# A change to a kernel

A Trainium2 kernel in raw Bass. Each change is traced through the code before it is run; then its result is given, and at the end why.

## The inputs

From the reference program:

~~~python
D_MODEL = 2048
BATCH = 1
SEQ = 1024
DEPTH = 1
GRID_W = 64
CTX_LEN = 256
D_MIX = D_MODEL
DIFF_HEADS = 8
DIFF_HEAD_DIM = 64
DIFF_V_DIM = 2 * DIFF_HEAD_DIM
ATT_W = DIFF_HEADS * DIFF_V_DIM
CONV_W = D_MIX - ATT_W
CONV_K = 31
Q_BLOCK = 128
ROPE_BASE = 10000.0
EPS = 1e-6
Q0 = 0
K0 = Q0 + DIFF_HEADS * 2 * DIFF_HEAD_DIM
V0 = K0 + DIFF_HEADS * 2 * DIFF_HEAD_DIM
GA0 = V0 + ATT_W
U0 = GA0 + ATT_W
GC0 = U0 + 2 * CONV_W
IN_W = GC0 + CONV_W
kernel_name = "hybrid_diffattn_conformer_dit_layer"
_drawn_inputs = setup_inputs
def setup_inputs(seed: int = 0) -> dict:
    key = jax.random.key(seed)
    ks = jax.random.split(key, 24)
    f32 = jnp.float32
    nrm = lambda k, s, sc: (jax.random.normal(k, s, f32) * sc)
    d = DIFF_HEAD_DIM
    return {
        "x": nrm(ks[0], (BATCH, SEQ, D_MODEL), 1.0),
        "c": nrm(ks[1], (BATCH, D_MODEL), 1.0),
        "ctx": nrm(ks[2], (BATCH, CTX_LEN, D_MODEL), 1.0),
        "c_ctx": nrm(ks[3], (D_MODEL,), 1.0),
        "w_ada": nrm(ks[4], (DEPTH, D_MODEL, 3 * D_MODEL), 0.5 * D_MODEL ** -0.5),
        "b_ada": nrm(ks[5], (DEPTH, 3 * D_MODEL), 0.02),
        "norm_g": 1.0 + nrm(ks[6], (DEPTH, D_MODEL), 0.02),
        "w_in": nrm(ks[7], (DEPTH, D_MODEL, IN_W), D_MODEL ** -0.5),
        "q_norm_g": 1.0 + nrm(ks[8], (DEPTH, d), 0.02),
        "k_norm_g": 1.0 + nrm(ks[9], (DEPTH, d), 0.02),
        "lam_q1": nrm(ks[10], (DEPTH, d), 0.1),
        "lam_k1": nrm(ks[11], (DEPTH, d), 0.1),
        "lam_q2": nrm(ks[12], (DEPTH, d), 0.1),
        "lam_k2": nrm(ks[13], (DEPTH, d), 0.1),
        "sub_norm_g": 1.0 + nrm(ks[14], (DEPTH, DIFF_V_DIM), 0.02),
        "conv_w": nrm(ks[15], (DEPTH, CONV_K, CONV_W), CONV_K ** -0.5),
        "conv_b": nrm(ks[16], (DEPTH, CONV_W), 0.02),
        "conv_ln_g": 1.0 + nrm(ks[17], (DEPTH, CONV_W), 0.02),
        "conv_ln_b": nrm(ks[18], (DEPTH, CONV_W), 0.02),
        "w_out": nrm(ks[19], (DEPTH, D_MIX, D_MODEL), D_MIX ** -0.5),
    }
def setup_inputs(seed=0):
    import zlib
    import numpy as np
    out = dict(_drawn_inputs(seed))
    spreads = {}
    factors = {'ctx': 3.704,
     'b_ada': 4.06,
     'norm_g': 8.0,
     'q_norm_g': 8.0,
     'k_norm_g': 8.0,
     'lam_q1': 64.0,
     'lam_k1': 5.545,
     'lam_q2': 64.0,
     'lam_k2': 49.32,
     'sub_norm_g': 30.56,
     'conv_b': 24.275,
     'conv_ln_g': 34.859,
     'conv_ln_b': 35.274}
    for name, (base, spread) in spreads.items():
        noise = np.random.default_rng([zlib.crc32(name.encode()), seed]).standard_normal(out[name].shape)
        drawn = base * np.exp(spread * noise) if base else spread * noise
        out[name] = __import__('jax').numpy.asarray(drawn.astype(out[name].dtype))
    for name, factor in factors.items():
        out[name] = (out[name] * factor).astype(out[name].dtype)
    return out
~~~

## The kernel

This version passes the check below. Parts that the changes do not touch are left out, as marked.

~~~python
from contextlib import ExitStack
import math
from types import SimpleNamespace
import numpy as np
import concourse.bass as bass
from concourse import mybir
F32 = mybir.dt.float32
F32R = mybir.dt.float32r
ALU = mybir.AluOpType
ACT = mybir.ActivationFunctionType
AXX = mybir.AxisListType.X
P = 128
D = 2048
JT = D // P
T = 1024
TC = 256
TT = T // P
HEADS = 8
DH = 64
# ... lines 20 to 29 left out
CH = 4
JC = JT // CH
KEYS = TC + T
# ... lines 33 to 35 left out
BANK = 512
# ... lines 37 to 58 left out
def build(nc, t):
    with ExitStack() as ctx:
        sem_names = []
        def sem(name):
            sem_names.append(name)
            return ctx.enter_context(nc.semaphore(name))
        base = (nc.sbuf_base + 31) // 32 * 32
        limit = nc.sbuf_usable_end // 32 * 32
        class Region:
            def __init__(self, start):
                self.at = start
            def take(self, name, cols, dtype=F32):
                h = nc.alloc_sbuf_tensor_at(name, [P, cols], dtype, offset=self.at)
                self.at += (cols * 4 + 31) // 32 * 32
                assert self.at <= limit, (name, self.at, limit)
                return h
# ... lines 75 to 77 left out
        def bank(b, n=1):
            return psum[:, b * BANK:(b + n) * BANK]
        ctx_kv_d = nc.dram_tensor("ctx_kv", [(N_U - N_VC) * P, TC], F32, kind="Internal").ap()
        proj_d = nc.dram_tensor("proj", [(N_END - N_GA) * P, T], F32, kind="Internal").ap()
        gate_d = nc.dram_tensor("gate_row", [1, D], F32, kind="Internal").ap()
# ... lines 83 to 98 left out
        projections(nc, t, sem, Region, base, bank, ctx_kv_d, proj_d, gate_d, load_k, load_q)
        attention(nc, t, sem, Region, base, bank, ctx_kv_d, proj_d, o_all, p0_sum, raw, load_k, load_q)
        output(nc, t, sem, Region, base, bank, proj_d, gate_d, o_all, p0_sum)
def projections(nc, t, sem, Region, base, bank, ctx_kv_d, proj_d, gate_d, load_k, load_q):
    r = Region(base)
    h_hi = r.take("h_hi", JT * T, F32R)[:].rearrange("p (j t) -> p j t", j=JT)
    lo_at = r.at
    h_lo = r.take("h_lo", JT * T, F32R)[:].rearrange("p (j t) -> p j t", j=JT)
    w_raw = r.take("w_raw", JT * P)[:].rearrange("p (c j n) -> p c j n", c=CH, n=P)
    w_hi = r.take("w_hi", JT * P, F32R)[:].rearrange("p (c j n) -> p c j n", c=CH, n=P)
    w_lo = r.take("w_lo", JT * P, F32R)[:].rearrange("p (c j n) -> p c j n", c=CH, n=P)
    shared_at = r.at
    assert shared_at == base + ROTARY_AT
    hc = r.take("hc", JT * 2 * TC, F32R)[:].rearrange("p (j t) -> p j t", j=JT)
    late_at = r.at
    stage = r.take("stage", 2 * T)[:].rearrange("p (s t) -> p s t", s=2)
    evac = r.take("evac", 2 * T)[:].rearrange("p (s t) -> p s t", s=2)
    y_pad = r.take("y_pad", T + 2 * HALO + 2)
    n_par = CONV_K + 3
    chan_par = r.take("chan_par", CT * n_par)[:].rearrange("p (i k) -> p i k", i=CT)
    tap_w = r.take("tap_w", n_par)
    block_ones = r.take("block_ones", P)
# ... lines 121 to 126 stand in the diff
    x_tok = s.take("x_tok", 2 * D)[:].rearrange("p (s d) -> p s d", s=2)
    x_sq = s.take("x_sq", D)
# ... lines 129 to 142 stand in the diff
    s = Region(shared_at)
    cos = s.take("cos", T)
    sin = s.take("sin", T)
    sq = s.take("sq", 2 * T)[:].rearrange("p (s t) -> p s t", s=2)
    roped = s.take("roped", 2 * T)[:].rearrange("p (s t) -> p s t", s=2)
    turned = s.take("turned", T)
    rstd = s.take("rstd", T)
    ada_v = t["w_ada"].rearrange("l (p j) n -> p (l j) n", p=P)
    w_v = t["w_in"].rearrange("l (p j) n -> p (l j) n", p=P)
    par_landed = sem("par_landed")
    ada_landed = [sem(f"ada_landed{c}") for c in range(CH)]
    ada_used = [sem(f"ada_used{c}") for c in range(CH)]
    ident_ready = sem("ident_ready")
    c_ready = sem("c_ready")
    rows_ready = sem("rows_ready")
    cols_done = sem("cols_done")
# ... lines 159 to 161 left out
    x_root = sem("x_root")
    x_recip = sem("x_recip")
    x_normed = sem("x_normed")
# ... lines 165 to 178 stand in the diff
    w_lo_ready = [sem(f"w_lo_ready{c}") for c in range(CH)]
    w_used = [sem(f"w_used{c}") for c in range(CH)]
    tile_done = w_used[CH - 1]
# ... lines 182 to 208 left out
    qk_turned = sem("qk_turned")
    qk_roped = sem("qk_roped")
    qk_recip = sem("qk_recip")
# ... lines 212 to 218 stand in the diff
        def _(sp):
            sp.dma_start(c_col[:, 0, :], t["c"].rearrange("l (p j) -> (l p) j", p=P)).then_inc(par_landed, 16)
            sp.dma_start(c_col[:, 1, :], t["c_ctx"].rearrange("(p j) -> p j", p=P)).then_inc(par_landed, 16)
            sp.dma_start(g_col[:], t["norm_g"].rearrange("l (p j) -> (l p) j", p=P)).then_inc(par_landed, 16)
# ... lines 223 to 229 stand in the diff
            for m in range(2):
                sp.dma_start(q_gain[m * DH:(m + 1) * DH, :], t["q_norm_g"].rearrange("l d -> d l")).then_inc(par_landed, 16)
                sp.dma_start(k_gain[m * DH:(m + 1) * DH, :], t["k_norm_g"].rearrange("l d -> d l")).then_inc(par_landed, 16)
            def load_ada(nb, first=False):
                for c in range(CH):
                    if not first:
                        sp.wait_ge(ada_used[c], nb)
# ... lines 237 to 243 stand in the diff
                    if not first:
                        sp.wait_ge(w_lo_ready[c], n)
                    sp.dma_start(w_raw[:, c], w_v[:, c * JC:(c + 1) * JC, bass.ds(col, P)]
                                 ).then_inc(w_landed[c], 16)
            def store_ctx(n, par, ready, count):
                sp.wait_ge(ready, count)
                sp.dma_start(ctx_kv_d[bass.ds(n * P, P), :], stage[:, par, 0:TC]).then_inc(stored[par], 16)
            def store(n, par):
                sp.dma_start(proj_d[bass.ds((n - N_GA) * P, P), :], stage[:, par, :]).then_inc(stored[par], 16)
# ... lines 253 to 255 left out
            def store_gc(n, par):
                sp.wait_ge(gate_used, n - N_GC + 2)
                store(n, par)
# ... lines 259 to 267 stand in the diff
                    load_w(2 * i + s_, V0 + (2 * i + s_) * P)
                    store_ctx(2 * i + s_ - 2, s_, ctx_freed, 2 * i + s_ - 1)
            for s_ in range(2):
# ... lines 271 to 275 left out
            with sp.Fori(2, 4) as i:
# ... lines 277 to 283 left out
            with sp.Fori(1, CT) as i:
# ... lines 285 to 335 left out
        def _(pe):
            pe.wait_ge(ident_ready, 2)
            pe.wait_ge(par_landed, 16 * N_PAR)
            for i in range(CT):
                mm = pe.matmul(bank(6)[:, i * n_par:(i + 1) * n_par], chan_rows[0:n_par, i * P:(i + 1) * P],
                               ident[0:n_par, 0:n_par], start=True, stop=True)
            mm.then_inc(cols_done, 1)
            def ada_block(nb, s_, first=False):
                for c in range(CH):
                    pe.wait_ge(ada_landed[c], 16 * (nb + 1))
                    if c == 0 and not first:
                        pe.wait_ge(rows_ready, nb - 1)
                    for j in range(JC):
                        mm = pe.matmul(bank(s_)[0:2, :], c_act[:, c * JC + j, :], ada_w[:, c, j, :],
                                       start=(c == 0 and j == 0), stop=(c == CH - 1 and j == JC - 1))
                    mm.then_inc(ada_used[c], 1)
            def turn_x(i, k, first=False):
                pe.wait_ge(x_normed, i + 1)
                if not first:
                    pe.wait_ge(xT_by_act, 2 * i)
                    pe.wait_ge(xT_by_dve, 2 * i)
                xv = x_tok[:, k, :].rearrange("p (c j) -> p j c", j=JT)
                for b in range(4):
                    for j in range(4):
                        mm = pe.transpose(bank(2 + b)[:, j * P:(j + 1) * P], xv[:, 4 * b + j, :], ident[:])
                    mm.then_inc(x_turned, 1)
            pe.wait_ge(c_ready, 1)
            ada_block(0, 0, first=True)
# ... lines 364 to 383 stand in the diff
                for c in range(CH):
                    pe.wait_ge(w_hi_ready[c], n + 1)
                    pe.wait_ge(w_lo_ready[c], n + 1)
                    for j in range(JC):
                        jj = c * JC + j
                        if head:
                            pe.wait_ge(hc_ready, jj + 1)
                        pe.matmul(bank(s_), w_hi[:, c, j, :], hc[:, jj, :], start=(jj == 0), stop=False,
                                  skip_group_check=True)
                        mm = pe.matmul(bank(s_)[:, 0:TC], w_lo[:, c, j, :], hc[:, jj, 0:TC], start=False,
                                       stop=(jj == JT - 1), skip_group_check=True)
                    mm.then_inc(w_used[c], 1)
            def ctx_sums(k, par):
                pe.wait_ge(ctx_squared, k + 1)
                pe.matmul(bank(4 + par)[:, 0:TC], block_ones[:], evac[:, par, 512:512 + TC], start=True, stop=True
# ... lines 399 to 411 left out
            def tile(n, s_):
                for c in range(CH):
                    pe.wait_ge(w_hi_ready[c], n + 1)
                    pe.wait_ge(w_lo_ready[c], n + 1)
                    for j in range(JC):
                        jj = c * JC + j
                        for w, x, last in ((w_hi, h_hi, False), (w_hi, h_lo, False), (w_lo, h_hi, jj == JT - 1)):
                            for hf in range(2):
                                mm = pe.matmul(bank(2 * s_ + hf), w[:, c, j, :], x[:, jj, hf * BANK:(hf + 1) * BANK],
                                               start=(jj == 0 and w is w_hi and x is h_hi), stop=last)
                    mm.then_inc(w_used[c], 1)
# ... lines 423 to 435 left out
            for i in range(CT):
                pe.wait_ge(conv_done, i + 1)
                for hf in range(2):
                    mm = pe.matmul(bank(4 + hf), mean_ones[:], conv[:, i, hf * BANK:(hf + 1) * BANK],
                                   start=(i == 0), stop=(i == CT - 1))
            mm.then_inc(mean_done, 1)
            pair(N_GA + 2)
            for i in range(CT):
                pe.wait_ge(ln_squared, i + 1)
                for hf in range(2):
                    mm = pe.matmul(bank(6 + hf), mean_ones[:], evac[:, i % 2, hf * BANK:(hf + 1) * BANK],
                                   start=(i == 0), stop=(i == CT - 1))
                mm.then_inc(ln_sq_used, 1)
# ... lines 449 to 452 left out
            def qk_sums(k, par):
                pe.wait_ge(psum_freed, N_K - N_U + k + 1)
                for hf in range(2):
                    mm = pe.matmul(bank(4 + hf), block_ones[:], sq[:, par, hf * BANK:(hf + 1) * BANK],
                                   start=True, stop=True)
                mm.then_inc(qk_summed, 1)
# ... lines 459 to 476 left out
        def _(act):
            act.wait_ge(par_landed, 16 * N_PAR)
            nc.scalar.activation(c_act[:].rearrange("p j v -> p v j"), c_col[:], ACT.Silu).then_inc(c_ready, 1)
            act.preload_act_table(ACT.Sqrt)
            act.wait_ge(eps_ready, 1)
            def norm_tile(i, k, half):
# ... lines 483 to 486 left out
                nc.scalar.activation(ln_x[:, 1, bass.ds(i, 1)], ln_x[:, 0, bass.ds(i, 1)], ACT.Sqrt, scale=1.0 / D,
                                     bias=eps_col).then_inc(x_root, 1)
            def copy_xT(i, dst, col):
                for b in range(2):
                    act.wait_ge(x_turned, 4 * i + b + 1)
                    nc.scalar.activation(dst[:, 4 * b:4 * b + 4, bass.ds(col, P)],
                                         bank(2 + b).rearrange("p (j c) -> p j c", j=4), ACT.Copy).then_inc(xT_by_act, 1)
            def copy_rows(nb, s_):
                act.wait_ge(ada_used[CH - 1], nb + 1)
                nc.scalar.activation(ada_rows[0:2, bass.ds(nb * BANK, BANK)], bank(s_)[0:2, :], ACT.Copy
                                     ).then_inc(rows_ready, 1)
            with act.Fori(0, TT // 2) as i:
                for k in range(2):
                    norm_tile(2 * i + k, k, i)
                    copy_rows(2 * i + k, k)
# ... lines 502 to 525 stand in the diff
                    act.wait_ge(ctx_freed, n - 1)
                nc.scalar.activation(evac[:, s_, TC:2 * TC], bank(s_)[:, TC:2 * TC], ACT.Copy).then_inc(ctx_half, 1)
            for n in range(2):
                split_w(n + 1)
                ctx_evac(n, n, freed=False)
            with act.Fori(1, 4) as i:
# ... lines 532 to 534 left out
            def ctx_square(k, par):
                act.wait_ge(ctx_freed, N_KC + k + 1)
                nc.scalar.activation(evac[:, par, 2 * TC:3 * TC], evac[:, par, 0:TC], ACT.Square).then_inc(ctx_squared, 1)
            def ctx_sqrt(k, par):
                act.wait_ge(ctx_summed, k + 1)
                nc.scalar.activation(evac[:, par, 3 * TC:4 * TC], bank(4 + par)[:, 0:TC], ACT.Sqrt,
                                     scale=1.0 / DH, bias=eps_col).then_inc(ctx_root, 1)
# ... lines 542 to 554 left out
            def glu_value(n, i, first=False):
# ... lines 556 to 559 left out
                nc.scalar.activation(evac[:, 0, :], bank(0, 2), ACT.Copy).then_inc(psum_freed, 1)
# ... lines 561 to 569 left out
            nc.scalar.activation(evac[:, 0, :], bank(0, 2), ACT.Copy).then_inc(psum_freed, 1)
# ... lines 571 to 574 left out
            def to_stage(n, s_, count, func, last=False):
# ... lines 576 to 579 left out
                nc.scalar.activation(stage[:, s_, :], bank(2 * s_, 2), func).then_inc(psum_freed, 1)
# ... lines 581 to 608 left out
            def qk_evac(n, k, s_, gain):
                split_w(n + 1)
                act.wait_ge(tile_done, n + 1)
                nc.scalar.activation(evac[:, s_, :], bank(2 * s_, 2), ACT.Copy, scale=gain).then_inc(qk_scaled, 1)
                nc.scalar.activation(sq[:, s_, :], bank(2 * s_, 2), ACT.Square).then_inc(psum_freed, 1)
            def qk_sqrt(k):
                act.wait_ge(qk_summed, k + 1)
                nc.scalar.activation(rstd[:], bank(4, 2), ACT.Sqrt, scale=1.0 / DH, bias=eps_col).then_inc(qk_root, 1)
# ... lines 617 to 641 left out
        def _(dve):
# ... lines 643 to 649 left out
            nc.vector.memset(y_pad[:, HALO + T:], 0.0)
            dve.wait_ge(cols_done, 1)
            nc.vector.tensor_copy(chan_par[:].rearrange("p i k -> p (i k)"), bank(6)[:, 0:CT * n_par]).then_inc(par_done, 1)
# ... lines 653 to 658 left out
            def copy_xT(i, dst, col):
                for b in range(2, 4):
                    dve.wait_ge(x_turned, 4 * i + b + 1)
                    nc.vector.tensor_copy(dst[:, 4 * b:4 * b + 4, bass.ds(col, P)],
                                          bank(2 + b).rearrange("p (j c) -> p j c", j=4)).then_inc(xT_by_dve, 1)
            with dve.Fori(0, TT // 2) as i:
                for k in range(2):
                    norm_tile(2 * i + k, k)
                    copy_xT(2 * i + k, xT, (2 * i + k) * P)
# ... lines 668 to 682 stand in the diff
            dve.wait_ge(mod_ready, 2)
# ... lines 684 to 702 stand in the diff
                dve.wait_ge(ctx_half, n + 1)
                if stores is not None:
# ... lines 705 to 710 stand in the diff
                for s_ in range(2):
                    ctx_v(2 * i + s_, s_, 16 * i)
            def ctx_k_sum(k, s_):
                dve.wait_ge(ctx_half, N_KC + k + 1)
                nc.vector.tensor_tensor(evac[:, s_, 0:TC], bank(s_)[:, 0:TC], evac[:, s_, TC:2 * TC], ALU.add
                                        ).then_inc(ctx_freed, 1)
            def ctx_k_norm(k, s_, stores):
                dve.wait_ge(ctx_root, k + 1)
                nc.vector.reciprocal(evac[:, s_, 3 * TC:4 * TC], evac[:, s_, 3 * TC:4 * TC]).then_inc(ctx_recip, 1)
                dve.wait_ge(ctx_recip, k + 1)
                dve.wait_ge(stored[s_], stores)
                nc.vector.scalar_tensor_tensor(out=stage[:, s_, 0:TC], in0=evac[:, s_, 0:TC], scalar=k_gain,
                                               in1=evac[:, s_, 3 * TC:4 * TC], op0=ALU.mult, op1=ALU.mult
# ... lines 724 to 735 left out
            def conv_tile(i):
# ... lines 737 to 744 left out
                for k in range(1, CONV_K):
# ... lines 746 to 748 left out
                    nc.vector.scalar_tensor_tensor(out=out, in0=y_pad[:, k:k + T], scalar=tap_w[:, k:k + 1], in1=acc,
                                                   op0=ALU.mult, op1=ALU.add).then_inc(conv_done if last else tap_done, 1)
# ... lines 751 to 754 left out
            for i in range(CT):
                nc.vector.tensor_tensor(conv[:, i, :], conv[:, i, :], bank(4, 2), ALU.subtract).then_inc(centred, 1)
# ... lines 757 to 771 left out
            def rope(k, s_, first=False):
# ... lines 773 to 781 left out
                nc.vector.tensor_tensor(roped[:, s_, :], roped[:, s_, :], turned[:], ALU.add).then_inc(qk_roped, 1)
            def qk_norm(k, s_, stores):
# ... lines 784 to 787 left out
                nc.vector.tensor_tensor(stage[:, s_, :], roped[:, s_, :], rstd[:], ALU.mult).then_inc(qk_done, 1)
# ... lines 789 to 800 left out
def attention(nc, t, sem, Region, base, bank, ctx_kv_d, proj_d, o_all, p0_sum, raw, load_k, load_q):
    r = Region(base)
    q_st = r.take("q_st", 2 * 2 * T, F32R)[:].rearrange("p (b m t) -> p b m t", b=2, m=2)
    k_hi = r.take("k_hi", 2 * 2 * KEYS, F32R)[:].rearrange("p (b m t) -> p b m t", b=2, m=2)
    k_lo = r.take("k_lo", 2 * 2 * KEYS, F32R)[:].rearrange("p (b m t) -> p b m t", b=2, m=2)
    v_hi = r.take("v_hi", 2 * KEYS, F32R)[:].rearrange("p (b t) -> p b t", b=2)
    v_lo = r.take("v_lo", 2 * KEYS, F32R)[:].rearrange("p (b t) -> p b t", b=2)
    q_raw, k_raw = raw.q, raw.k
# ... lines 809 to 811 left out
    QG = 2 * P
# ... lines 813 to 823 left out
    lam_dots = r.take("lam_dots", 2)
    lam_exp = r.take("lam_exp", 2)
    neg_lam = r.take("neg_lam", 1)
    ones_row = r.take("ones_row", P)
# ... lines 828 to 844 left out
    ones_ready = sem("ones_ready")
    lam_step = sem("lam_step")
    lam_spread = sem("lam_spread")
    lam_ready = sem("lam_ready")
    k_rounded = sem("k_rounded")
    q_rounded = sem("q_rounded")
    k_split = sem("k_split")
    q_split = sem("q_split")
# ... lines 853 to 865 left out
    with nc.Block(name="attention") as block:
        @block.sync
        def _(sp):
            def load_v(h):
                sp.dma_start(v_raw[:, 0:TC], ctx_kv_d[bass.ds(h * P, P), :]).then_inc(v_landed, 16)
                sp.dma_start(v_raw[:, TC:], proj_d[bass.ds((N_V - N_GA) * P + h * P, P), :]).then_inc(v_landed, 16)
# ... lines 872 to 874 left out
            with sp.Fori(1, HEADS) as h:
                sp.wait_ge(k_split, 2 * h)
                load_k(sp, h)
                sp.wait_ge(q_split, 2 * h)
                load_q(sp, h)
                sp.wait_ge(v_read, h)
# ... lines 881 to 889 stand in the diff
                    mm = pe.transpose(bank(to)[:, (k - k0) * P:(k - k0 + 1) * P], v_raw[:, k * P:(k + 1) * P], ident[:])
                mm.then_inc(turned, 1)
            def scores(h, st, b, m, s_, first=False):
                if st == 0 and m == 0:
                    pe.wait_ge(k_split, 2 * (h + 1))
                    pe.wait_ge(q_split, 2 * (h + 1))
                if not first:
                    pe.wait_ge(exp_done[m], s_)
                q = q_st[:, b, m, st * P:(st + 1) * P]
                for c0 in range(0, KEYS, BANK):
                    c1 = min(c0 + BANK, KEYS)
                    out = bank(3 * m, 3)[:, c0:c1]
                    pe.matmul(out, q, k_hi[:, b, m, c0:c1], start=True, stop=False)
                    mm = pe.matmul(out, q, k_lo[:, b, m, c0:c1], start=False, stop=True)
                mm.then_inc(scores_done[m], 1)
            def turn_diff(h, st, s_, rd):
# ... lines 906 to 914 left out
                for k in range(k0, k1):
                    mm = pe.transpose(bank(7 if rd == 1 else 6)[:, (k - k0) * P:(k - k0 + 1) * P],
                                      diff[:, st % 2, k * P:(k + 1) * P], ident[:])
                mm.then_inc(turned7 if rd == 1 else turned6, 1)
            def product_v(h, st, b, s_, k0, k1):
# ... lines 920 to 923 left out
                for k in range(k0, k1):
                    if k == ROUNDS[2][0]:
                        pe.wait_ge(free6, use6(s_, 1) + 1)
                    vh, vl = v_hi[:, b, k * P:(k + 1) * P], v_lo[:, b, k * P:(k + 1) * P]
                    mm = split_matmuls(pe, bank(7)[:, 0:QG], vh, vl, dT_hi[:, g, k, :], dT_lo[:, g, k, :],
# ... lines 929 to 934 stand in the diff
                if rd:
                    pe.wait_ge(free6, rd)
                turn_v(0, rd, 6, turned6)
# ... lines 938 to 969 left out
            with pe.Fori(0, HEADS // 2 - 1) as i:
                head(2 * i + 1, 1)
                head(2 * i + 2, 0)
            head(HEADS - 1, 1, last=True)
# ... lines 974 to 982 stand in the diff
                nc.scalar.activation(k_hi[:, b, m, :], k_raw[:, m, :], ACT.Copy).then_inc(k_rounded, 1)
            def round_q(h, b):
                act.wait_ge(q_landed, 32 * (h + 1))
                nc.scalar.activation(q_st[:, b], q_raw[:], ACT.Copy).then_inc(q_rounded, 1)
            def v_high(rd, b, frm, done):
                k0, k1 = ROUNDS[rd]
                nc.scalar.activation(v_hi[:, b, k0 * P:k1 * P], bank(frm)[:, 0:(k1 - k0) * P], ACT.Copy).then_inc(done, 1)
            def exp(st, m, s_, first=False):
# ... lines 991 to 994 left out
                nc.scalar.activation(prob[:, st % 2, m, :], bank(3 * m, 3)[:, 0:KEYS], ACT.Exp, scale=SCALE,
                                     bias=neg_top[:, st % 2, m:m + 1], accum_out=row_sum).then_inc(exp_done[m], 1)
            def diff_high(h, st, s_, rd):
# ... lines 998 to 1004 left out
                nc.scalar.activation(dT_hi[:, st // 2 % 2, k0:k1, (st % 2) * P:(st % 2 + 1) * P],
                                     bank(7 if rd == 1 else 6)[:, 0:(k1 - k0) * P].rearrange("p (k q) -> p k q", q=P),
                                     ACT.Copy).then_inc(hi7 if rd == 1 else hi6, 1)
            def copy_o(h, st):
                act.wait_ge(pv_done, 4 * h + st // 2 + 3)
                nc.scalar.activation(o_all[:, bass.ds(h, 1), (st - 1) * P:(st + 1) * P].rearrange("p h t -> p (h t)"),
                                     bank(7)[:, 0:QG], ACT.Copy).then_inc(o_copied, 1)
# ... lines 1012 to 1017 stand in the diff
            exp(0, 0, 0, first=True)
            exp(0, 1, 0, first=True)
# ... lines 1020 to 1050 left out
        def _(pool):
            pool.memset(ident[:], 0.0).then_inc(id_ready, 1)
            pool.wait_ge(id_ready, 1)
            pool.affine_select(out=ident[:], in_=ident[:], compare_op=ALU.not_equal, fill=1.0, base=0,
                               pattern=[[-1, P]], channel_multiplier=1).then_inc(id_ready, 1)
            def low_k(h, b, m):
                pool.wait_ge(k_rounded, 2 * h + m + 1)
                pool.tensor_tensor(k_lo[:, b, m, :], k_raw[:, m, :], k_hi[:, b, m, :].bitcast(F32), ALU.subtract
                                   ).then_inc(k_split, 1)
            def low_q(h, b, m):
                pool.wait_ge(q_rounded, h + 1)
                pool.tensor_tensor(q_st[DH:P, b, m, :], q_raw[DH:P, m, :], q_st[DH:P, b, m, :].bitcast(F32), ALU.subtract
                                   ).then_inc(q_split, 1)
            def split_low(h, b):
                for m in range(2):
                    low_k(h, b, m)
                pool.wait_ge(k_split, 2 * (h + 1))
# ... lines 1068 to 1080 stand in the diff
                                        ).then_inc(lam_ready, 1)
            dve.wait_ge(lam_ready, 2)
            for k in range(2):
                nc.vector.tensor_reduce(lam_dots[0:1, k:k + 1], lam_tmp[0:1, k, :], AXX, ALU.add).then_inc(lam_step, 1)
            dve.wait_ge(lam_step, 3)
            nc.vector.scalar_tensor_tensor(out=neg_lam[:], in0=lam_exp[:, 0:1], scalar=LAM_INIT, in1=lam_exp[:, 1:2],
                                           op0=ALU.add, op1=ALU.subtract).then_inc(lam_ready, 1)
# ... lines 1088 to 1090 left out
            def v_low(rd, b, frm, done):
                k0, k1 = ROUNDS[rd]
                part = slice(k0 * P, k1 * P)
                nc.vector.tensor_tensor(v_lo[:, b, part], bank(frm)[:, 0:(k1 - k0) * P], v_hi[:, b, part].bitcast(F32),
                                        ALU.subtract).then_inc(done, 1)
# ... lines 1096 to 1115 left out
            def difference(st, s_):
                dve.wait_ge(factor_ready, s_ + 1)
                nc.vector.scalar_tensor_tensor(out=diff[:, st % 2, :], in0=prob[:, st % 2, 1, :],
                                               scalar=map1_factor[:, st % 2:st % 2 + 1], in1=prob[:, st % 2, 0, :],
                                               op0=ALU.mult, op1=ALU.add).then_inc(diff_ready, 1)
# ... lines 1121 to 1178 left out
def output(nc, t, sem, Region, base, bank, proj_d, gate_d, o_all, p0_sum):
    GROUPS = 8
    GT = 4
# ... lines 1182 to 1186 left out
    m_lo = r.take("m_lo", JT * T, F32R)[:].rearrange("p (k t) -> p k t", k=JT)
    mixed = Region(lo_at).take("mixed", JT * T)[:].rearrange("p (k t) -> p k t", k=JT)
    o_sq = Region(base + CONV_T * T * 4).take("o_sq", HEADS * T)[:].rearrange("p (h t) -> p h t", h=HEADS)
    wo_raw = r.take("wo_raw", RING * BANK)[:].rearrange("p (s n) -> p s n", s=RING)
    wo_hi = r.take("wo_hi", RING * BANK, F32R)[:].rearrange("p (s n) -> p s n", s=RING)
    wo_lo = r.take("wo_lo", RING * BANK, F32R)[:].rearrange("p (s n) -> p s n", s=RING)
    gate = r.take("gate", D)
    xy = r.take("xy", GT * BANK)[:].rearrange("p (s n) -> p s n", s=GT)
    tmp_at = r.at
    tmp = r.take("tmp", 2 * BANK)[:].rearrange("p (s n) -> p s n", s=2)
    diag = Region(tmp_at).take("diag", TT * P)[:].rearrange("p (t q) -> p t q", t=TT)
    ident = r.take("ident_c", P)
    ones = r.take("ones_c", P)
    root = r.take("root", HEADS * TT)
    no_overflow = r.take("no_overflow", HEADS * TT)
    head_gain = r.take("head_gain", 1)
    p0_sq = r.take("p0_sq", HEADS * TT)
# ... lines 1204 to 1209 stand in the diff
    wo_lo_ready = [sem(f"wo_lo_ready{k}") for k in range(RING)]
    wo_used = [sem(f"wo_used{k}") for k in range(RING)]
# ... lines 1212 to 1233 left out
    with nc.Block(name="output") as block:
        @block.sync
        def _(sp):
            def columns(cb):
                return bass.ds((cb + 1) * BANK - BANK, BANK)
# ... lines 1239 to 1244 left out
            def group(g, half, cb, first=False):
# ... lines 1246 to 1248 left out
                for k in range(JT):
                    load_w(uses[k // RING], k, cb, first and k < RING)
                    if first and 0 <= k - RING + 1 < 4:
# ... lines 1252 to 1264 stand in the diff
            sp.dma_start(head_gain[:], t["sub_norm_g"].rearrange("l d -> d l")).then_inc(gain_landed, 16)
            group(0, 0, 0, first=True)
            group(1, 1, 0)
            with sp.Fori(1, GROUPS // 2) as cb:
# ... lines 1269 to 1271 left out
            sp.dma_start(out_v[:, 1, :, D - BANK:D], xy[:]).then_inc(out_stored, 16)
            sp.wait_ge(out_stored, 16 * GROUPS)
        @block.gpsimd
        def _(pool):
            pool.memset(ident[:], 0.0).then_inc(id2_ready, 1)
            pool.wait_ge(id2_ready, 1)
            pool.affine_select(out=ident[:], in_=ident[:], compare_op=ALU.not_equal, fill=1.0, base=0,
                               pattern=[[-1, P]], channel_multiplier=1).then_inc(id2_ready, 1)
            with pool.Fori(0, GROUPS * JT // RING) as n:
# ... lines 1281 to 1285 left out
        def _(pe):
            pe.wait_ge(const_ready, 1)
            for h in range(HEADS):
                pe.wait_ge(o_squared, h + 1)
                for tt in range(TT):
                    mm = pe.matmul(bank(4)[:, h * TT + tt:h * TT + tt + 1], o_sq[:, h, tt * P:(tt + 1) * P], ones[:, 0:1],
                                   start=True, stop=True, skip_group_check=True)
            mm.then_inc(o_summed, 1)
            def spread_norm(h):
# ... lines 1295 to 1297 left out
                for tt in range(TT):
                    b = 4 + 2 * (h % 2) + tt // 4
                    mm = pe.matmul(bank(b)[:, (tt % 4) * P:(tt % 4 + 1) * P], ones[:], diag[:, tt, :],
                                   start=True, stop=True, skip_group_check=True)
                mm.then_inc(spread, 1)
            def group(g, half, first=False):
                for k in range(JT):
# ... lines 1305 to 1315 left out
                    for q in range(GT):
# ... lines 1317 to 1322 left out
                        mm = split_matmuls(pe, bank(half * GT + q), m_hi[:, k, tok], m_lo[:, k, tok],
                                           wo_hi[:, s_, :], wo_lo[:, s_, :], k == 0, k == JT - 1)
                        if k == JT - 1:
                            mm.then_inc(sum_done, 1)
                    if k < JT - 1:
                        mm.then_inc(wo_used[s_], 1)
# ... lines 1329 to 1332 left out
            pe.wait_ge(o_normed, HEADS)
# ... lines 1334 to 1338 left out
        def _(act):
# ... lines 1340 to 1342 left out
            def round_w(g, k, first=False):
# ... lines 1344 to 1348 left out
                nc.scalar.activation(wo_hi[:, s_, :], wo_raw[:, s_, :], ACT.Copy).then_inc(wo_hi_ready[s_], 1)
            def round_mix(k):
                nc.scalar.activation(m_hi[:, k, :], mixed[:, k, :], ACT.Copy).then_inc(mix_rounded, 1)
# ... lines 1352 to 1369 left out
        def _(dve):
# ... lines 1371 to 1386 left out
            nc.vector.scalar_tensor_tensor(out=no_overflow[:], in0=p0_sq[:], scalar=SQ_OVERFLOW,
                                           in1=bank(4)[:, 0:HEADS * TT], op0=ALU.mult, op1=ALU.is_gt).then_inc(o_recip, 1)
            nc.vector.scalar_tensor_tensor(out=root[:], in0=p0_sq[:], scalar=P * EPS * O_DOWN ** 2,
                                           in1=bank(4)[:, 0:HEADS * TT], op0=ALU.mult, op1=ALU.add).then_inc(o_recip, 1)
# ... lines 1391 to 1396 left out
            def spread_diag(h):
                if h >= 1:
                    dve.wait_ge(spread, h)
                nc.vector.tensor_tensor(diag[:], ident[:].unsqueeze(1).to_broadcast([P, TT, P]),
                                        root[:, h * TT:(h + 1) * TT].unsqueeze(2).to_broadcast([P, TT, P]), ALU.mult
                                        ).then_inc(diag_ready, 1)
# ... lines 1403 to 1408 stand in the diff
                k = CONV_T + h
                dve.wait_ge(spread, h + 1)
                nc.vector.scalar_tensor_tensor(out=o_all[:, h, :], in0=o_all[:, h, :], scalar=head_gain[:],
# ... lines 1412 to 1417 left out
            def result(g, half, cb):
                for q in range(GT):
                    dve.wait_ge(sum_done, 4 * g + q + 1)
                    if q == 0:
                        dve.wait_ge(xo_landed, 16 * (g + 1))
                    nc.vector.tensor_tensor(tmp[:, q % 2, :], bank(half * GT + q), gate[:, bass.ds(cb * BANK, BANK)], ALU.mult
# ... lines 1424 to 1430 stand in the diff
_INS = ["x", "c", "ctx", "c_ctx", "w_ada", "b_ada", "norm_g", "w_in", "q_norm_g", "k_norm_g", "lam_q1", "lam_k1",
        "lam_q2", "lam_k2", "sub_norm_g", "conv_w", "conv_b", "conv_ln_g", "conv_ln_b", "w_out"]
def kernel(**inputs):
# ... lines 1434 to 1444 left out
    tensors["out"] = nc.dram_tensor("out_0_dram", (1, T, D), F32, kind="ExternalOutput").ap()
# ... lines 1446 to 1449 left out
~~~

## The check

Each version is built for the chip and then run in the instruction-level simulator with its race detector on. The run must end, and the outputs must be finite and agree with the reference within bounds. A version can fail by a data race, a semaphore race, a deadlock, NaN or inf, wrong values, a read of memory that it has not written, or a refusal by the build. The simulator fills memory that was never written with NaN and refuses most reads of bytes that still belong to an earlier tile. The race detector takes semaphore waits and drains, with what follows from them, as order. Queue order serves between TensorE's matmuls and transposes, except in the row-tile case below; on another engine it does not order a compute instruction's write after an earlier compute instruction's read, whatever the distance. It also counts as data races, when nothing orders them, two engines on one PSUM bank and 32-partition quadrant, reads included; two matmuls from different row tiles of one tiling mode into one bank and quadrant; and two Pool instructions in which different Q7 cores both read or both write the same 16 partitions, the cores being counted from each operand's start partition. A wait on an engine's compute instruction covers its earlier compute instructions. Most reads of SBUF or PSUM bytes last written under another tensor's name are refused, padding included.

## Change 1, to the kernel above

~~~diff
--- before.py
+++ after.py
@@ -121,6 +121,10 @@
     mean_ones = r.take("mean_ones", P)
     eps_col, q_gain, k_gain = (r.take(name, 1)[:] for name in ("eps_col", "q_gain", "k_gain"))
     mod = r.take("mod", 4 * JT)[:].rearrange("p (k j v) -> p k j v", k=2, v=2)
+    c_act = r.take("c_act", 2 * JT)[:].rearrange("p (j v) -> p j v", v=2)
+    gate_w = Region(base + 2 * JT * T * 4 + JT * P * 4).take("gate_w", 2 * JC * BANK)[:].rearrange(
+        "p (s j n) -> p s j n", s=2, n=BANK)
+    gate_row = stage.rearrange("p s t -> p (s t)")
     xT = Region(lo_at).take("xT", JT * T)[:].rearrange("p (j t) -> p j t", j=JT)
     s = Region(base)
     ada_w = s.take("ada_w", CH * JC * BANK)[:].rearrange("p (c j n) -> p c j n", c=CH, n=BANK)
@@ -129,14 +133,12 @@
     chan_rows = s.take("chan_rows", CONV_W)
     ident = s.take("ident", P)
     c_col = s.take("c_col", 2 * JT)[:].rearrange("p (v j) -> p v j", v=2)
-    c_act = s.take("c_act", 2 * JT)[:].rearrange("p (j v) -> p j v", v=2)
     ln_x = s.take("ln_x", 3 * (TT + 2))[:].rearrange("p (k t) -> p k t", k=3)
     g_col = s.take("g_col", JT)
     b_col = s.take("b_col", 2 * JT)[:].rearrange("p (k j) -> p k j", k=2)
     assert s.at <= lo_at
     s = Region(shared_at)
-    ada_rows = s.take("ada_rows", 3 * D)
-    b_gate = s.take("b_gate", D)
+    ada_rows = s.take("ada_rows", 2 * D)
     s = Region(late_at)
     xcT = s.take("xcT", JT * TC)[:].rearrange("p (j t) -> p j t", j=JT)
     conv = Region(shared_at).take("conv", CT * T)[:].rearrange("p (i t) -> p i t", i=CT)
@@ -165,14 +167,13 @@
     x_turned = sem("x_turned")
     xT_by_act = sem("xT_by_act")
     xT_by_dve = sem("xT_by_dve")
-    hc_mod = sem("hc_mod")
-    hc_hi = sem("hc_hi")
+    modulated = sem("modulated")
+    rounded = sem("rounded")
     hc_ready = sem("hc_ready")
-    h_mod = sem("h_mod")
-    h_hi_done = sem("h_hi_done")
     h_ready = sem("h_ready")
     par_done = sem("par_done")
     mod_step = sem("mod_step")
+    gate_row_ready = sem("gate_row_ready")
     gate_stored = sem("gate_stored")
     w_landed = [sem(f"w_landed{c}") for c in range(CH)]
     w_hi_ready = [sem(f"w_hi_ready{c}") for c in range(CH)]
@@ -212,7 +213,9 @@
     qk_summed = sem("qk_summed")
     qk_root = sem("qk_root")
     qk_done = sem("qk_done")
-    N_PAR = 14
+    N_PAR = 13
+    MOD_BLOCKS = 2 * D // BANK
+    ADA_BLOCKS = 3 * D // BANK
     X_TILES = TT + 2
     with nc.Block(name="projections") as block:
         @block.sync
@@ -223,7 +226,6 @@
             for k in range(2):
                 sp.dma_start(b_col[:, k, :], t["b_ada"][:, k * D:(k + 1) * D].rearrange("l (p j) -> (l p) j", p=P)
                              ).then_inc(par_landed, 16)
-            sp.dma_start(b_gate[0:1, :], t["b_ada"][:, 2 * D:]).then_inc(par_landed, 16)
             sp.dma_start(chan_rows[0:CONV_K, :], t["conv_w"].rearrange("l k n -> (l k) n")).then_inc(par_landed, 16)
             for k, name in enumerate(("conv_b", "conv_ln_g", "conv_ln_b")):
                 sp.dma_start(chan_rows[CONV_K + k:CONV_K + k + 1, :], t[name]).then_inc(par_landed, 16)
@@ -237,7 +239,7 @@
                     sp.dma_start(ada_w[:, c], ada_v[:, c * JC:(c + 1) * JC, bass.ds(nb * BANK, BANK)]
                                  ).then_inc(ada_landed[c], 16)
             load_ada(0, first=True)
-            with sp.Fori(1, 12) as nb:
+            with sp.Fori(1, MOD_BLOCKS) as nb:
                 load_ada(nb)
             def load_w(n, col, first=False):
                 for c in range(CH):
@@ -259,9 +261,17 @@
             def store_qk(n, par):
                 sp.wait_ge(qk_done, n - N_K + 1)
                 store(n, par)
-            sp.wait_ge(mod_step, 1)
-            sp.dma_start(gate_d, ada_rows[0:1, 2 * D:3 * D]).then_inc(gate_stored, 16)
             load_w(0, V0, first=True)
+            for nb in range(MOD_BLOCKS, ADA_BLOCKS):
+                for c in range(CH):
+                    if c >= 2:
+                        sp.wait_ge(ada_used[c - 2], nb + 1)
+                    elif nb > MOD_BLOCKS:
+                        sp.wait_ge(ada_used[c + 2], nb)
+                    sp.dma_start(gate_w[:, c % 2], ada_v[:, c * JC:(c + 1) * JC, nb * BANK:(nb + 1) * BANK]
+                                 ).then_inc(ada_landed[c], 16)
+            sp.wait_ge(gate_row_ready, ADA_BLOCKS - MOD_BLOCKS)
+            sp.dma_start(gate_d, gate_row[0:1, :]).then_inc(gate_stored, 16)
             load_w(1, V0 + P)
             with sp.Fori(1, 4) as i:
                 for s_ in range(2):
@@ -364,20 +374,35 @@
             turn_x(0, 0, first=True)
             ada_block(1, 1, first=True)
             turn_x(1, 1)
-            with pe.Fori(1, 5) as i:
+            with pe.Fori(1, 3) as i:
                 for s_ in range(2):
                     ada_block(2 * i + s_, s_)
                     turn_x(2 * i + s_, s_)
-            for nb in (10, 11):
-                ada_block(nb, nb % 2)
-            pe.wait_ge(rows_ready, 12)
-            pe.wait_ge(par_done, 1)
-            for k in range(2):
+            def to_columns(k):
                 for j in range(JT):
                     rows = ada_rows[0:2, k * D:(k + 1) * D].rearrange("v (c j) -> v j c", j=JT)[:, j, :]
                     mm = pe.matmul(bank(6)[:, 2 * (k * JT + j):2 * (k * JT + j) + 2], rows, ident[0:2, 0:2],
                                    start=True, stop=True)
-            mm.then_inc(cols_done, 1)
+                return mm
+            pe.wait_ge(rows_ready, MOD_BLOCKS // 2)
+            pe.wait_ge(par_done, 1)
+            to_columns(0)
+            for i in range(MOD_BLOCKS - 2, MOD_BLOCKS):
+                ada_block(i, i % 2)
+                turn_x(i, i % 2)
+            for k in range(2):
+                turn_x(TT + k, k)
+            pe.wait_ge(rows_ready, MOD_BLOCKS)
+            to_columns(1).then_inc(cols_done, 1)
+            pe.wait_ge(xT_by_act, 2 * X_TILES)
+            pe.wait_ge(xT_by_dve, 2 * X_TILES)
+            for nb in range(MOD_BLOCKS, ADA_BLOCKS):
+                for c in range(CH):
+                    pe.wait_ge(ada_landed[c], 16 * (nb + 1))
+                    for j in range(JC):
+                        mm = pe.matmul(bank(2 + nb - MOD_BLOCKS)[0:2, :], c_act[:, c * JC + j, :], gate_w[:, c % 2, j, :],
+                                       start=(c == 0 and j == 0), stop=(c == CH - 1 and j == JC - 1))
+                    mm.then_inc(ada_used[c], 1)
             def ctx_tile(n, s_, head=False, second=False):
                 if not (head or second):
                     pe.wait_ge(ctx_freed, n - 1)
@@ -502,24 +527,25 @@
                     copy_xT(2 * i + k, xT, (2 * i + k) * P)
             for k in range(2):
                 norm_tile(TT + k, k, TT // 2)
-                copy_rows(TT + k, k)
                 copy_xT(TT + k, xcT, k * P)
-            for nb in (10, 11):
-                copy_rows(nb, nb % 2)
             def split_w(n, first=False):
                 for c in range(CH):
                     act.wait_ge(w_landed[c], 16 * (n + 1))
                     if not first:
                         act.wait_ge(w_used[c], n)
                     nc.scalar.activation(w_hi[:, c], w_raw[:, c], ACT.Copy).then_inc(w_hi_ready[c], 1)
+            for j in range(JT):
+                act.wait_ge(modulated, j + 1)
+                nc.scalar.activation(hc[:, j, 0:TC], xcT[:, j, :], ACT.Copy).then_inc(rounded, 1)
+            for j in range(JT):
+                act.wait_ge(modulated, JT + j + 1)
+                nc.scalar.activation(h_hi[:, j, :], xT[:, j, :], ACT.Copy).then_inc(rounded, 1)
+            act.wait_ge(ada_used[CH - 1], ADA_BLOCKS)
             split_w(0, first=True)
-            act.wait_ge(gate_stored, 16)
-            for j in range(JT):
-                act.wait_ge(hc_mod, j + 1)
-                nc.scalar.activation(hc[:, j, 0:TC], xcT[:, j, :], ACT.Copy).then_inc(hc_hi, 1)
-            for j in range(JT):
-                act.wait_ge(h_mod, j + 1)
-                nc.scalar.activation(h_hi[:, j, :], xT[:, j, :], ACT.Copy).then_inc(h_hi_done, 1)
+            act.wait_ge(hc_ready, JT)
+            for q in range(ADA_BLOCKS - MOD_BLOCKS):
+                nc.scalar.activation(gate_row[0:1, q * BANK:(q + 1) * BANK], bank(2 + q)[0:1, :], ACT.Copy
+                                     ).then_inc(gate_row_ready, 1)
             def ctx_evac(n, s_, freed=True):
                 act.wait_ge(tile_done, n + 1)
                 if freed:
@@ -668,15 +694,12 @@
             for k in range(2):
                 norm_tile(TT + k, k)
                 copy_xT(TT + k, xcT, k * P)
-            dve.wait_ge(rows_ready, 12)
-            nc.vector.tensor_tensor(ada_rows[0:1, 2 * D:], ada_rows[0:1, 2 * D:], b_gate[0:1, :], ALU.add
-                                    ).then_inc(mod_step, 1)
             dve.wait_ge(cols_done, 2)
             cols = bank(6)[:, 0:4 * JT].rearrange("p (k j v) -> p k j v", k=2, v=2)
             for v in range(2):
                 nc.vector.tensor_tensor(mod[:, 1, :, v], cols[:, 0, :, v], b_col[:, 0, :], ALU.add)
                 nc.vector.tensor_tensor(mod[:, 0, :, v], cols[:, 1, :, v], b_col[:, 1, :], ALU.add).then_inc(mod_step, 1)
-            dve.wait_ge(mod_step, 3)
+            dve.wait_ge(mod_step, 2)
             for v in range(2):
                 nc.vector.scalar_tensor_tensor(out=mod[:, 0, :, v], in0=mod[:, 0, :, v], scalar=1.0, in1=g_col[:],
                                                op0=ALU.add, op1=ALU.mult).then_inc(mod_ready, 1)
@@ -684,19 +707,19 @@
             dve.wait_ge(xT_by_act, 2 * X_TILES)
             for j in range(JT):
                 nc.vector.tensor_scalar(xcT[:, j, :], xcT[:, j, :], mod[:, 0, j, 1:2], mod[:, 1, j, 1:2], ALU.mult, ALU.add
-                                        ).then_inc(hc_mod, 1)
+                                        ).then_inc(modulated, 1)
             for j in range(JT):
-                dve.wait_ge(hc_hi, j + 1)
+                dve.wait_ge(rounded, j + 1)
                 nc.vector.tensor_tensor(hc[:, j, TC:2 * TC], xcT[:, j, :], hc[:, j, 0:TC].bitcast(F32), ALU.subtract
                                         ).then_inc(hc_ready, 1)
             for j in range(JT):
                 nc.vector.tensor_scalar(xT[:, j, :], xT[:, j, :], mod[:, 0, j, 0:1], mod[:, 1, j, 0:1], ALU.mult, ALU.add
-                                        ).then_inc(h_mod, 1)
+                                        ).then_inc(modulated, 1)
                 if j >= 1:
-                    dve.wait_ge(h_hi_done, j)
+                    dve.wait_ge(rounded, JT + j)
                     nc.vector.tensor_tensor(h_lo[:, j - 1, :], xT[:, j - 1, :], h_hi[:, j - 1, :].bitcast(F32), ALU.subtract
                                             ).then_inc(h_ready, 1)
-            dve.wait_ge(h_hi_done, JT)
+            dve.wait_ge(rounded, 2 * JT)
             nc.vector.tensor_tensor(h_lo[:, JT - 1, :], xT[:, JT - 1, :], h_hi[:, JT - 1, :].bitcast(F32), ALU.subtract
                                     ).then_inc(h_ready, 1)
             def ctx_v(n, s_, stores):
@@ -705,6 +728,7 @@
                     dve.wait_ge(stored[s_], stores)
                 nc.vector.tensor_tensor(stage[:, s_, 0:TC], bank(s_)[:, 0:TC], evac[:, s_, TC:2 * TC], ALU.add
                                         ).then_inc(ctx_freed, 1)
+            dve.wait_ge(gate_stored, 16)
             for n in range(2):
                 ctx_v(n, n, None)
             with dve.Fori(1, 4) as i:
@@ -881,9 +905,6 @@
                 load_v(h)
         @block.tensor
         def _(pe):
-            pe.wait_ge(lam_step, 2)
-            pe.wait_ge(ones_ready, 1)
-            pe.matmul(bank(7)[:, 0:2], ones_row[0:1, :], lam_dots[0:1, :], start=True, stop=True).then_inc(lam_spread, 1)
             def turn_v(h, rd, to, turned):
                 k0, k1 = ROUNDS[rd]
                 for k in range(k0, k1):
@@ -929,6 +950,9 @@
                                        k == 0, k == KT - 1)
                 if k1 == KT:
                     mm.then_inc(pv_done, 1)
+            pe.wait_ge(lam_step, 2)
+            pe.wait_ge(ones_ready, 1)
+            pe.matmul(bank(7)[:, 0:2], ones_row[0:1, :], lam_dots[0:1, :], start=True, stop=True).then_inc(lam_spread, 1)
             pe.wait_ge(id_ready, 2)
             pe.wait_ge(v_landed, 32)
             for rd in range(3):
@@ -974,9 +998,6 @@
         @block.scalar
         def _(act):
             act.sem_inc(o_copied, 1)
-            act.preload_act_table(ACT.Exp)
-            act.wait_ge(lam_spread, 1)
-            nc.scalar.activation(lam_exp[:], bank(7)[:, 0:2], ACT.Exp).then_inc(lam_step, 1)
             def round_k(h, b, m):
                 if m == 0:
                     act.wait_ge(k_landed, 64 * (h + 1))
@@ -1012,6 +1033,9 @@
             round_k(0, 0, 0)
             round_k(0, 0, 1)
             round_q(0, 0)
+            act.preload_act_table(ACT.Exp)
+            act.wait_ge(lam_spread, 1)
+            nc.scalar.activation(lam_exp[:], bank(7)[:, 0:2], ACT.Exp).then_inc(lam_step, 1)
             for rd in range(3):
                 act.wait_ge(turned6, rd + 1)
                 v_high(rd, 0, 6, hi6)
@@ -1068,13 +1092,22 @@
                 for m in range(2):
                     low_q(h, b, m)
                 pool.wait_ge(q_split, 2 * (h + 1))
-            with pool.Fori(0, HEADS // 2) as i:
-                for b in range(2):
-                    split_low(2 * i + b, b)
+            with pool.Fori(0, HEADS // 2 - 1) as i:
+                split_low(2 * i + 1, 1)
+                split_low(2 * i + 2, 0)
+            split_low(HEADS - 1, 1)
         @block.vector
         def _(dve):
             nc.vector.memset(ones_row[0:1, :], 1.0).then_inc(ones_ready, 1)
             dve.sem_inc(free7, 1)
+            for m in range(2):
+                dve.wait_ge(k_rounded, m + 1)
+                nc.vector.tensor_tensor(k_lo[:, 0, m, :], k_raw[:, m, :], k_hi[:, 0, m, :].bitcast(F32), ALU.subtract
+                                        ).then_inc(k_split, 1)
+            dve.wait_ge(q_rounded, 1)
+            for m in range(2):
+                nc.vector.tensor_tensor(q_st[DH:P, 0, m, :], q_raw[DH:P, m, :], q_st[DH:P, 0, m, :].bitcast(F32),
+                                        ALU.subtract).then_inc(q_split, 1)
             dve.wait_ge(lam_landed, 64)
             for k in range(2):
                 nc.vector.tensor_tensor(lam_tmp[0:1, k, :], lam_rows[0:1, 2 * k, :], lam_rows[0:1, 2 * k + 1, :], ALU.mult
@@ -1204,6 +1237,7 @@
     assert r.at <= o_all_start(nc), r.at
     gain_landed = sem("gain_landed")
     gate_landed = sem("gate_landed")
+    gate_biased = sem("gate_biased")
     mix_landed = [sem(f"mix_landed{k}") for k in range(JT // 4)]
     wo_landed = [sem(f"wo_landed{k}") for k in range(RING)]
     wo_hi_ready = [sem(f"wo_hi_ready{k}") for k in range(RING)]
@@ -1252,13 +1286,17 @@
                         for kk in range(4 * (k - RING + 1), 4 * (k - RING + 2)):
                             row = w_row(kk)[1]
                             sp.dma_start(mixed[:, kk, :], proj_d[row:row + P, :]).then_inc(mix_landed[kk // 4], 16)
+                    if k == 4 and first:
+                        sp.dma_start(gate[:], gate_d.to_broadcast([P, D])).then_inc(gate_landed, 16)
+                        sp.dma_start(xy[:].rearrange("p s n -> p (s n)"), t["b_ada"][:, 2 * D:].to_broadcast([P, D])
+                                     ).then_inc(gate_landed, 16)
                     if k == 4 and not first:
                         sp.wait_ge(y_done, 4 * g)
                         last_cb = cb if half else cb - 1
                         sp.dma_start(out_v[:, 1 - half, :, columns(last_cb)], xy[:]).then_inc(out_stored, 16)
                     if k == 8:
                         if first:
-                            sp.dma_start(gate[:], gate_d.to_broadcast([P, D])).then_inc(gate_landed, 16)
+                            sp.wait_ge(gate_biased, 1)
                         else:
                             sp.wait_ge(out_stored, 16 * g)
                         sp.dma_start(xy[:], x_v[:, half, :, columns(cb)]).then_inc(xo_landed, 16)
@@ -1403,6 +1441,8 @@
             spread_diag(0)
             for k in range(RING, CONV_T):
                 low_mix(k)
+            dve.wait_ge(gate_landed, 32)
+            nc.vector.tensor_tensor(gate[:], gate[:], xy[:].rearrange("p s n -> p (s n)"), ALU.add).then_inc(gate_biased, 1)
             for h in range(HEADS):
                 if h + 1 < HEADS:
                     spread_diag(h + 1)
@@ -1424,7 +1464,7 @@
                                             ).then_inc(sum_freed, 1)
                     dve.wait_ge(sum_freed, 4 * g + q + 1)
                     nc.vector.tensor_tensor(xy[:, q, :], xy[:, q, :], tmp[:, q % 2, :], ALU.add).then_inc(y_done, 1)
-            dve.wait_ge(gate_landed, 16)
+            dve.wait_ge(gate_biased, 1)
             with dve.Fori(0, GROUPS // 2) as cb:
                 for half in range(2):
                     result(2 * cb + half, half, cb)
~~~

### Trace

1. The diff in order:
 - `c_act` moves into `r`. `gate_w` is laid over `w_hi`/`w_lo`, `gate_row` is a view of `stage`, and `ada_rows` shrinks to 2*D.
 - Semaphores are merged into `modulated` and `rounded`; `gate_row_ready` is new; `N_PAR` becomes 13; the block counts become 8 and 12.
 - SP loses the `b_gate` load, loads 8 ada blocks, then `load_w(0)`, then 4 gate blocks through two slots, then stores the gate.
 - PE splits the column turns in bank 6 and puts the gate matmuls in banks 2..5.
 - ACT rounds first, then splits w, then copies the gate row. DVE drops the gate add, renumbers waits and waits on `gate_stored`.
 - Attention: the lambda work moves later, and DVE does head 0's low parts.
 - Output: the gate bias is added through `xy`, with `gate_biased`.

2. Addresses. h_hi and h_lo take 65536 bytes each and w_raw takes 8192. `gate_w` starts at 139264, which is where `w_hi` starts, and takes 2*4*512*4 = 16384 bytes, exactly `w_hi` + `w_lo`. In `r`: shared_at 155648, hc 32768, stage 8192 and evac 8192 reach 204800. Then come y_pad 4224 (with HALO = 15), chan_par 1088, tap_w 160, the two ones 1024, three columns 96, mod 256 and c_act 128, in all 211776. The Trainium skill gives about 208 KiB, or 212992 bytes, as usable, which leaves 1216 for `base`. The value of `base` is not printed; the growth is 128 bytes.

3. Counts. par_landed DMAs: 3 (c, c_ctx, g) + 2 (b_col) + 1 (conv_w) + 3 + 4 (gains) = 13, equal to `N_PAR`. `copy_rows` runs for nb 0..7, so `rows_ready` ends at 8. `to_columns(0)` waits for 4, which covers columns 0..2047. `cols_done` reaches 2 after `to_columns(1)`. `mod_step` gets two increments and DVE waits for 2. These agree.

4. PE order: blocks 0 and 1, loop blocks 2..5, `to_columns(0)`, blocks 6 and 7, turns 8 and 9. Could block 6 wait on something behind it? It needs `rows_ready` 5, from `copy_rows(4)`, which needs only block 4. Bank 6 is freed by `par_done`. Turn 9 waits `xT_by_act` 18, from tiles 0..8. Nothing circular appears here.

5. The gate loads on SP. `ada_landed[c]` is the same semaphore that blocks 0..7 use. For block 7, `load_ada(7)` waits `ada_used[c]` >= 7 and issues a DMA that takes `ada_landed[c]` from 112 to 128. `load_w(0, V0, first=True)` then has no wait. At nb = 8:
 - c = 0: `c >= 2` is false and `nb > MOD_BLOCKS` is false, so the DMA into `gate_w[:, 0]` goes out with no wait and adds 16 to `ada_landed[0]`.
 - c = 1: the same, adding 16 to `ada_landed[1]`.
 - c = 2: waits `ada_used[0]` >= 9, hence block 8's chunk 0 is consumed.
 - nb = 9, c = 0: waits `ada_used[2]` >= 9; nb = 11, c = 3: waits `ada_used[1]` >= 12. Slot reuse is right.

6. Is block 7's DMA on `ada_landed[0]` known to have ended when block 8's is issued? SP's last waits are `ada_used[0..3]` >= 7, which say that block 6 is consumed. Only PE's `pe.wait_ge(ada_landed[0], 16 * 8)` inside `ada_block(7, 1)` observes block 7, and SP does not wait on anything after it. Both DMAs are therefore in flight on one semaphore while PE waits for 128.

7. Could issue from one queue order the two? The Trainium skill's DMA page says completion is not FIFO per issuing engine, and that two DMAs in flight on one semaphore can fill each other's count; it asks for one semaphore per in-flight slot. From 112, increments of block 8's transfer can help reach 128 before all of block 7's `ada_w[:, 0]` has landed. The wait can be met by different increments, and PE would then read `ada_w` chunk 0 unordered with its write. The same holds for c = 1. The old loop always had `sp.wait_ge(ada_used[c], nb)` for each reissue, so there the previous DMA was proved complete. This suspicion stays open and follows to a failure.

8. Other places in projections. ACT writes `gate_row` over `xcT` after `hc_ready` 16; each of those followed `rounded`, so both engines' reads of xcT are over. ACT reads banks 2..5 after `ada_used[3]` >= 12. The context tiles use banks 0 and 1, and later users of banks 2..5 need a later `w_hi_ready`, which follows the copies on ACT. `split_w(0)` writes over `gate_w` only after that same wait. DVE's `gate_stored` wait stands before the first `stage` write. ACT's h_hi overwrite of `ada_w` and `ident` follows `cols_done`, and `c_act` no longer lies there.

9. Could that chain deadlock? ACT needs DVE's `modulated` up to 32, DVE needs ACT's `rounded` and no gate result before h_lo is done; the gate matmuls need SP loads, which wait only on PE. It runs through.

10. Attention. `k_split` now gets 2 from DVE, then Pool's. Can Pool's arrive early? Pool's head 1 needs `k_rounded` 3, behind load_k(1), behind `sp.wait_ge(k_split, 2 * h)` = 2, so only DVE can meet it. `q_split` closes the same way through load_q(1). DVE's q operands all start at partition 64. ACT's `round_k` and `round_q` stand before its `lam_spread` wait, so DVE reaches the lambda work and PE's `lam_step` 2 is met.

11. Output. Two DMAs on `gate_landed` and a wait for the total 32 are unambiguous. `xy` holds 4*512 = 2048 columns = D. SP reloads `xy` only after `gate_biased` 1. DVE gets there after `low_mix` up to CONV_T; `range(RING, CONV_T)` suggests the conv mixes are issued by k = 8, before SP's wait. The lines of `load_w` and `low_mix` are left out.

12. Weighing: the arithmetic, overlays and dependency chains hold. The one open place is the unwaited issue of block 8's first two gate chunks on `ada_landed[0]` and `ada_landed[1]` while block 7's loads may be in flight. That does not depend on a rare schedule for a detector that takes waits and drains, with what follows from them, as order. The forecast is a semaphore race at PE's wait for 128 on `ada_landed[0]`; a data race on `ada_w` would be its consequence.

Verdict before the run: it fails with a semaphore race (chance of passing: 21 in 100).

### Result

The version failed with a semaphore race.

~~~text
SemaphoreRace: SP (I-145) increments semaphore 103:ada_landed0 from 128 to 144 and is not ordered after PE (I-1353)'s wait for it >= 128, which can be met by SP (I-120) (incremented it to 128) and also by this update: on hardware the wait may pass after either.
~~~

## Trying a fix

Steps 5 to 7 found it: I-120 is block 7's load, I-1353 is PE's wait for 128 in `ada_block(7, 1)`, and I-145 is block 8's unwaited chunk 0, raising `ada_landed0` to 144. Chunk 1 has the same slip. Each needs SP to wait for `ada_used[c]` >= 8 first.

~~~diff
--- before.py
+++ after.py
@@ -269,4 +269,6 @@
                     elif nb > MOD_BLOCKS:
                         sp.wait_ge(ada_used[c + 2], nb)
+                    else:
+                        sp.wait_ge(ada_used[c], nb)
                     sp.dma_start(gate_w[:, c % 2], ada_v[:, c * JC:(c + 1) * JC, nb * BANK:(nb + 1) * BANK]
                                  ).then_inc(ada_landed[c], 16)
~~~

PE's eighth increment of `ada_used[c]` follows its wait for 128 on `ada_landed[c]`, so the increment to 144 becomes ordered after that wait for both chunks. Later gate loads already wait on a block 8 or later use. No deadlock is added: the `ada_used[0]` >= 9 wait for chunk 2 already required block 7 to finish. No count or space changes. The remaining risk is a second fault in the attention or output parts, partly resting on left-out lines. Chance of passing: 82 in 100.

The patched version passed the check.

The run confirms that the added wait closes the race on both chunks, though chunk 1 was not tested alone, and that no second fault was hidden in this check; the patched version was not run on a chip. The patch cures the fault. It gives up issuing each of block 8's first two chunk loads before PE has used the same chunk of block 7, though later chunks of block 7 may still be in flight; separate semaphores for the gate loads could keep the earlier issue.

## Why change 1 failed

The deciding rule is in the Trainium skill's DMA page: two DMAs in flight on one semaphore can fill each other's count. Before the change, `sp.wait_ge(ada_used[c], nb)` stood before every reissue, gate blocks included. A chip could be harmed too, since PE may read `ada_w` before all of it has landed; no run shows that.

The trace in hindsight. Steps 5 to 7 decided it, and their facts hold: the unwaited issue at nb = 8, the count from 112 to 128, and the rule on shared counts. Recounted: 13 parameter loads, `gate_w` 16384 bytes, `r` ending at 211776. Step 2 rested on HALO and on `base`, whose values are not printed; step 11 guessed at the left-out `low_mix` and `load_w`. The patched version keeps those lines and passes, which settles the doubts of both under this check.

To carry over. When a loop that reissues DMAs on one semaphore is continued by a second loop into another buffer, check that the second loop's first increments are ordered after the waits on the first loop's last loads, or after the increments that those waits count; otherwise give the second loop its own semaphores. A free buffer does not free the semaphore.
